# A change to a kernel

A Trainium2 kernel in raw Bass. Each change is traced through the code before it is run; then its result is given, and at the end why.

## The inputs

From the reference program:

~~~python
D_MODEL = 2048
BATCH = 1
SEQ = 256
DEPTH = 1
MLA_HEADS = 16
MLA_QK_DIM = 128
MLA_V_DIM = 128
MLA_Q_RANK = 512
MLA_KV_RANK = 256
IDX_HEADS = 16
IDX_DIM = 64
IDX_TOPK_MAX = 256
Q_BLOCK = 128
GLA_HEADS = 4
GLA_KEY_DIM = D_MODEL // 2
GLA_VAL_DIM = D_MODEL
GLA_GATE_RANK = 16
GLA_GATE_TAU = 16.0
GLA_CHUNK = 64
FFN_HIDDEN = -(-8 * D_MODEL // (3 * 256)) * 256
N_MIXERS = 2
DEEPNORM_ALPHA = (2 * DEPTH) ** 0.25
DEEPNORM_BETA = (8 * DEPTH) ** -0.25
NORM_EPS = 1e-5
kernel_name = "hybrid_dsa_gla_deepnorm"
_drawn_inputs = setup_inputs
def setup_inputs(seed: int = 0) -> dict:
    key = jax.random.key(seed)
    ks = iter(jax.random.split(key, 64))
    def nrm(shape, scale):
        return jax.random.normal(next(ks), shape, jnp.float32) * scale
    def gain(n):
        return 1.0 + nrm((n,), 0.02)
    D, F = D_MODEL, FFN_HIDDEN
    beta = DEEPNORM_BETA
    inp = {"x": nrm((BATCH, SEQ, D), 1.0)}
    inp["l0_w_in"] = nrm((D, MLA_Q_RANK + MLA_KV_RANK + IDX_DIM + IDX_HEADS), D ** -0.5)
    inp["l0_q_norm"] = gain(MLA_Q_RANK)
    inp["l0_kv_norm"] = gain(MLA_KV_RANK)
    inp["l0_w_uq"] = nrm((MLA_Q_RANK, MLA_HEADS * MLA_QK_DIM), MLA_Q_RANK ** -0.5)
    inp["l0_w_qidx"] = nrm((MLA_Q_RANK, IDX_HEADS * IDX_DIM), MLA_Q_RANK ** -0.5)
    inp["l0_w_uk"] = nrm((MLA_HEADS, MLA_QK_DIM, MLA_KV_RANK), MLA_KV_RANK ** -0.5)
    inp["l0_w_uv"] = nrm((MLA_HEADS, MLA_KV_RANK, MLA_V_DIM), MLA_KV_RANK ** -0.5)
    inp["l0_w_out"] = nrm((MLA_HEADS * MLA_V_DIM, D), beta * (MLA_HEADS * MLA_V_DIM) ** -0.5)
    inp["l0_ln1_g"] = gain(D)
    inp["l0_ln1_b"] = nrm((D,), 0.02)
    inp["l0_ffn_gate"] = nrm((D, F), D ** -0.5)
    inp["l0_ffn_up"] = nrm((D, F), D ** -0.5)
    inp["l0_ffn_down"] = nrm((F, D), beta * F ** -0.5)
    inp["l0_ln2_g"] = gain(D)
    inp["l0_ln2_b"] = nrm((D,), 0.02)
    inp["l1_w_in"] = nrm((D, 2 * GLA_KEY_DIM + 2 * GLA_VAL_DIM + GLA_GATE_RANK), D ** -0.5)
    inp["l1_w_gk_up"] = nrm((GLA_GATE_RANK, GLA_KEY_DIM), GLA_GATE_RANK ** -0.5)
    inp["l1_b_gk"] = nrm((GLA_KEY_DIM,), 0.1)
    inp["l1_head_norm"] = gain(GLA_VAL_DIM // GLA_HEADS)
    inp["l1_w_out"] = nrm((GLA_VAL_DIM, D), beta * GLA_VAL_DIM ** -0.5)
    inp["l1_ln1_g"] = gain(D)
    inp["l1_ln1_b"] = nrm((D,), 0.02)
    inp["l1_ffn_gate"] = nrm((D, F), D ** -0.5)
    inp["l1_ffn_up"] = nrm((D, F), D ** -0.5)
    inp["l1_ffn_down"] = nrm((F, D), beta * F ** -0.5)
    inp["l1_ln2_g"] = gain(D)
    inp["l1_ln2_b"] = nrm((D,), 0.02)
    return inp
def setup_inputs(seed=0):
    import zlib
    import numpy as np
    out = dict(_drawn_inputs(seed))
    spreads = {}
    factors = {'l0_q_norm': 5.219,
     'l0_kv_norm': 8.0,
     'l0_ln1_g': 2.674,
     'l0_ln1_b': 2.734,
     'l0_ln2_g': 2.791,
     'l0_ln2_b': 2.75}
    for name, (base, spread) in spreads.items():
        noise = np.random.default_rng([zlib.crc32(name.encode()), seed]).standard_normal(out[name].shape)
        drawn = base * np.exp(spread * noise) if base else spread * noise
        out[name] = __import__('jax').numpy.asarray(drawn.astype(out[name].dtype))
    for name, factor in factors.items():
        out[name] = (out[name] * factor).astype(out[name].dtype)
    return out
~~~

## The kernel

This version passes the check below. Parts that the changes do not touch are left out, as marked.

~~~python
from contextlib import ExitStack
import numpy as np
import concourse.bass as bass
from concourse import mybir
F32 = mybir.dt.float32
F32R = mybir.dt.float32r
ACT = mybir.ActivationFunctionType
ALU = mybir.AluOpType
AX = mybir.AxisListType
P = 128
D = 2048
S = 256
TOK = S // P
KD = D // P
Q_RANK = 512
KV_RANK = 256
IDX_DIM = 64
IDX_HEADS = 16
HEADS = 16
HD = 128
TOPK = min(256, S // 4)
FFN = 5632
KF = FFN // P
ALPHA = 2.0 ** 0.25
EPS = 1e-5
ATTN_SCALE = HD ** -0.5
IDX_SCALE = (IDX_HEADS ** -0.5) * (IDX_DIM ** -0.5)
W_IN = Q_RANK + KV_RANK + IDX_DIM + IDX_HEADS
KQ = Q_RANK // P
KV = KV_RANK // P
GH = 4
GROUPS = HEADS // GH
KEYS = S + P
MASKED = 1e30
NOT_CAUSAL = -3.0e38
TAKEN = -3.4e38
RAW_ELEMS = 2048
HALF = RAW_ELEMS // 2
RING = 4
R_IN = 0
X_BLOCKS = (0, 2)
IN_BLOCKS = (1, 3, 4, 5, 6, 7, 8, 9)
R_QIDX = 10
R_GROUP = 12
R_OUT = R_GROUP + 2 * GROUPS
R_FFN = R_OUT + KD
R_DOWN = R_FFN + 2 * KF
DOWN_K = (6, 5) * 4
X_HALVES = 2 * len(X_BLOCKS)
M_QIDX = 0
M_GROUP = M_QIDX + IDX_HEADS * IDX_DIM // P
M_PER_GROUP = 2 * GH + TOK
M_OUT = M_GROUP + GROUPS * M_PER_GROUP
M_DOWN = M_OUT + KD
def ring_index(v):
    x_before = sum(1 for b in X_BLOCKS for h in (0, 1) if 2 * b + h < v)
    return v - x_before
def layer_kernel(nc, a):
    ctx = ExitStack()
    with ctx:
        def sb(name, shape, dt=F32):
            return ctx.enter_context(nc.sbuf_tensor(name, shape, dt))
        def sem(name):
            return ctx.enter_context(nc.semaphore(name))
# ... lines 65 to 67 left out
        base_a = nc.sbuf_base
        act_t = sb("act_t", [P, KD, 2, S], F32R)
        base_r = nc.sbuf_base
        hid_t = sb("hid_t", [P, KF, 2, S], F32R)
# ... lines 72 to 79 left out
        ln1_gb = sb("ln1_gb", [P, 2, KD])
        def at(base):
            offset = [base]
            def place(name, shape, dt=F32):
                t = nc.alloc_sbuf_tensor_at(name, shape, dt, offset=offset[0])
                offset[0] += int(np.prod(shape[1:])) * 4
                return t
            return place
        place = at(base_a)
# ... lines 89 to 95 left out
        place = at(base_r)
        o_t = place("o_t", [P, HEADS, 2, S], F32R)
        PROJ = Q_RANK + KV_RANK + 2 * IDX_DIM + IDX_HEADS
# ... lines 99 to 102 left out
        qidx_t = place("qidx_t", [P, IDX_HEADS * IDX_DIM // P, S])
        relu = place("relu", [P, 2, KEYS])
        neg_s = place("neg_s", [P, 2, KEYS])
        prob = place("prob", [P, 2, KEYS])
        prob_t = place("prob_t", [P, 2, KEYS])
        sq = place("sq", [P, Q_RANK])
        rms_g = place("rms_g", [P, KQ + KV])
        place = at(base_a)
        ln_rows = place("ln_rows", [P, 4, D])
        ssq = small[:, 0:4]
        rms_v = small[:, 4:8]
        rstd4 = small[:, 8:12]
# ... lines 115 to 120 left out
        row_sum = sb("row_sum", [P, 2, TOK])
        row_inv = sb("row_inv", [P, 2, TOK])
        acc = ctx.enter_context(nc.psum_tensor("acc", [P, 4, 512], F32))
        tp = ctx.enter_context(nc.psum_tensor("tp", [P, 4, 512], F32))
        raw_full = [sem(f"raw_full{i}") for i in range(RING)]
        const_full = sem("const_full")
        rms_full = sem("rms_full")
        xn_full = sem("xn_full")
        rows_full = sem("rows_full")
        out_done = sem("out_done")
        hi_done = sem("hi_done")
        lo_done = sem("lo_done")
        pe_used = sem("pe_used")
        ident_done = sem("ident_done")
        in_full = sem("in_full")
        ssq_done = sem("ssq_done")
        rms_var = sem("rms_var")
        rms_sqrt = sem("rms_sqrt")
# ... lines 139 to 156 left out
        exp_done = sem("exp_done")
        inv_done = sem("inv_done")
        prob_done = sem("prob_done")
        pt_full = sem("pt_full")
        pt_done = sem("pt_done")
        pv_full = sem("pv_full")
        o_hi = sem("o_hi")
        o_lo = sem("o_lo")
# ... lines 165 to 181 left out
        ffn_hi = sem("ffn_hi")
        ffn_lo = sem("ffn_lo")
        x1_step = sem("x1_step")
# ... lines 185 to 191 left out
        def flat(name):
            return a[name].rearrange("n p e -> (n p) e")
        w_out_rows, w_gu_rows, w_down_rows = flat("w_out"), flat("w_gu"), flat("w_down")
        def used_out(tile, half):
            return (pe_used, KD + tile + 1) if half == 0 else (acc_full, M_OUT + tile + 1)
        def used_ffn(tile, j):
            return (pe_used, 2 * KD + 3 * tile + j + 1) if j < 3 else (ffn_full, tile + 1)
        def used_down(tile, j):
            return (pe_used, 2 * KD + 3 * KF + 7 * tile + j + 1) if j < 7 else (acc_full, M_DOWN + tile + 1)
        def used_static(v):
            if v < 2 * R_QIDX:
                return pe_used, sum(1 for b in IN_BLOCKS for h in (0, 1) if 2 * b + h <= v)
            if v < 2 * R_GROUP:
                return acc_full, 2 * (v - 2 * R_QIDX) + 2
            if v < 2 * R_OUT:
                g, j = divmod(v - 2 * R_GROUP, 4)
                return acc_full, M_GROUP + g * M_PER_GROUP + (2, 4, 8, 10)[j]
            return used_out(*divmod(v - 2 * R_OUT, 2))
        @block.sync
        def _(sp):
            def load(r, slot, dst_elems, src, first=False):
                if not first:
                    sp.wait_ge(lo_done, 2 * r - 6)
                sp.dma_start(raw[:, slot, 0:dst_elems], src).then_inc(raw_full[slot], 16)
            for r in range(R_QIDX):
                if r in X_BLOCKS:
                    load(r, r % RING, RAW_ELEMS, a["x_t"][X_BLOCKS.index(r)], first=r < RING)
                else:
                    load(r, r % RING, 2 * W_IN, a["w_in"][in_raw[r]], first=r < RING)
            for n in range(2):
                load(R_QIDX + n, (R_QIDX + n) % RING, RAW_ELEMS, a["w_qidx"][n])
            for g in range(GROUPS):
                r = R_GROUP + 2 * g
                load(r, r % RING, RAW_ELEMS, a["w_uq"][g])
                load(r + 1, (r + 1) % RING, RAW_ELEMS, a["w_ukv"][g])
                if g == 0:
                    sp.dma_start(xn[:], a["x"].rearrange("(t p) d -> p t d", p=P)).then_inc(xn_full, 16)
            with sp.Fori(0, KD // RING) as i:
                for j in range(RING):
                    load(R_OUT + i * RING + j, j, RAW_ELEMS, w_out_rows[bass.ds((i * RING + j) * P, P), :])
            with sp.Fori(0, KF // 2) as i:
                for j in range(RING):
                    load(R_FFN + i * RING + j, j, RAW_ELEMS, w_gu_rows[bass.ds((i * RING + j) * P, P), :])
            for n in range(RING):
                load(R_DOWN + n, n, 11 * P, a["w_down"][n])
            sp.wait_ge(ffn_full, KF)
            for n in range(4):
                row = a["ln_rows"][n:n + 1, :].broadcast_to([P, D])
                sp.dma_start(ln_rows[:, n, :], row).then_inc(rows_full, 16)
            with sp.Fori(1, KD) as i:
                for j in range(RING):
                    load(R_DOWN + i * RING + j, j, 11 * P, w_down_rows[bass.ds((i * RING + j) * P, P), :])
            for c in range(4):
                for t in range(TOK):
                    sp.wait_ge(y_done, 2 * c + t + 1)
                    sp.dma_start(a["out"][t * P:(t + 1) * P, c * 512:(c + 1) * 512],
                                 xn[:, t, c * 512:(c + 1) * 512]).then_inc(out_done, 16)
            sp.wait_ge(out_done, 16 * 8)
        @block.scalar
        def _(act):
            act.dma_start(ln1_gb[:], a["ln1_gb_t"]).then_inc(const_full, 16)
            def hi_static(v):
                r, half = divmod(v, 2)
                if half == 0:
                    act.wait_ge(raw_full[r % RING], 16 * (r // RING + 1))
                if r in X_BLOCKS:
                    k0 = 8 * X_BLOCKS.index(r) + 4 * half
                    src = raw[:, r % RING, half * HALF:(half + 1) * HALF].rearrange("p (k s) -> p k s", s=S)
                    act.activation(act_t[:, k0:k0 + 4, 0, :], src, ACT.Copy).then_inc(hi_done, 1)
                    return
                w = ring_index(v)
                if w >= RING:
                    prev = next(u for u in range(v) if ring_index(u) == w - RING and u // 2 not in X_BLOCKS)
                    act.wait_ge(*used_static(prev))
                n = W_IN if r < R_QIDX else HALF
                act.activation(w_hi[:, w % RING, 0:n], raw[:, r % RING, half * n:(half + 1) * n],
                               ACT.Copy).then_inc(hi_done, 1)
            def take_low(m):
                act.wait_ge(acc_full, m + 1)
                if m >= 2:
                    act.wait_ge(comb_done, m - 1)
                act.activation(low[:, m % 2, :], acc[:, m % 4, S:2 * S], ACT.Copy).then_inc(low_done, 1)
# ... lines 274 to 313 left out
            for h in range(IDX_HEADS):
# ... lines 315 to 317 left out
                act.activation(relu[:, h % 2, :], tp[:, h % 4, 0:KEYS], ACT.Relu,
                               scale=IDX_SCALE).then_inc(relu_done, 1)
            def piece(s):
                g, j = divmod(s, 4)
                m0 = M_GROUP + g * M_PER_GROUP
                if j < 3:
                    for m in {0: (0, 1), 1: (2, 3), 2: (4, 5, 6, 7)}[j]:
                        take_low(m0 + m)
                else:
                    for t in range(TOK):
                        m = m0 + 8 + t
                        act.wait_ge(acc_full, m + 1)
                        act.activation(v_n[:, g % 2, t, 0:S], acc[:, m % 4, 0:S], ACT.Copy)\
                           .then_inc(low_done, 1)
            for s in range(4):
                piece(s)
                hi_static(2 * R_GROUP + 4 + s)
            for s in range(HEADS + 2):
                if s + 4 < HEADS:
                    piece(s + 4)
                    hi_static(2 * R_GROUP + 8 + s)
                if s < HEADS:
                    for t in range(TOK):
                        act.wait_ge(min_done, 2 * s + t + 1)
                        cols = slice(0, P) if t == 0 else slice(P, KEYS)
                        act.activation(prob[:, s % 2, cols], neg_s[:, s % 2, cols], ACT.Exp, scale=-1.0,
                                       bias=row_min[:, s % 2, t:t + 1],
                                       accum_out=row_sum[:, s % 2, t:t + 1]).then_inc(exp_done, 1)
                if 1 <= s <= HEADS:
                    act.wait_ge(pt_full, s)
                    if s >= 3:
                        act.wait_ge(pv_full, s - 2)
                    act.activation(prob_t[:, (s - 1) % 2, :], tp[:, 2, 0:KEYS], ACT.Copy).then_inc(pt_done, 1)
                if s >= 2:
                    act.wait_ge(pv_full, s - 1)
                    act.activation(o_t[:, s - 2, 0, :], tp[:, 3, (s % 2) * S:(s % 2 + 1) * S], ACT.Copy)\
                       .then_inc(o_hi, 1)
            def hi_loop(used, raw_count, half, slot, n=HALF, first=None):
                first = half * n if first is None else first
                if half == 0:
                    act.wait_ge(raw_full[slot], 16 * raw_count)
                act.wait_ge(*used)
                act.activation(w_hi[:, (2 * slot + half) % RING, 0:n], raw[:, slot, first:first + n],
                               ACT.Copy).then_inc(hi_done, 1)
            def take_low_loop(m, bank, c):
                act.wait_ge(acc_full, m + 1)
                act.wait_ge(comb_done, m - 1)
                act.activation(low[:, c, :], acc[:, bank, S:2 * S], ACT.Copy).then_inc(low_done, 1)
            def out_tile(c, i):
                tile = RING * i + c
                for half in (0, 1):
                    hi_loop(used_out(tile - 2, half), R_OUT // RING + 1 + i, half, c)
                take_low_loop(M_OUT + tile - 2, (c - 2) % 4, c % 2)
# ... lines 371 to 386 left out
            def ffn_low_step(tile, c):
                act.wait_ge(ffn_full, tile + 1)
                act.activation(low[:], acc[:, 2 * c:2 * c + 2, S:2 * S], ACT.Copy).then_inc(ffn_low, 1)
            def ffn_silu_step(tile):
                act.wait_ge(ffn_comb, tile + 1)
                act.activation(sig[:], comb[:, 0, :], ACT.Silu).then_inc(ffn_sig, 1)
            def ffn_hi_step(tile):
                act.wait_ge(ffn_hid, tile + 1)
                act.activation(hid_flat[:, bass.ds(tile * 2 * S, S)], hid[:], ACT.Copy).then_inc(ffn_hi, 1)
            def ffn_tile(c, i, older=True):
                tile = 2 * i + c
                for j in range(4):
                    hi_loop(used_ffn(tile - 1, j), R_FFN // RING + 1 + i, j % 2, 2 * c + j // 2)
                    if j == 0 and older:
                        ffn_silu_step(tile - 2)
                    if j == 1 and older:
                        ffn_hi_step(tile - 2)
                ffn_low_step(tile - 1, 1 - c)
            ffn_tile(1, 0, older=False)
            with act.Fori(1, KF // 2) as i:
                ffn_tile(0, i)
                ffn_tile(1, i)
            def down_half(j, i):
                used = used_down(i, j - 4) if j >= 4 else \
                    used_ffn(KF - 1, j) if isinstance(i, int) and i == 0 else used_down(i - 1, j + 4)
                hi_loop(used, R_DOWN // RING + 1 + i, j % 2, j // 2,
                        n=DOWN_K[j] * P, first=(j % 2) * DOWN_K[0] * P)
# ... lines 414 to 423 left out
            def down_tile(c, i):
                for j in range(8):
                    down_half(j, 2 * i + c)
                    if j == 3:
                        take_low_loop(M_DOWN + 2 * i + c - 1, 1 - c, 1 - c)
# ... lines 429 to 442 left out
        def _(dve):
            def lo_static(v):
                r, half = divmod(v, 2)
                dve.wait_ge(hi_done, v + 1)
                if r in X_BLOCKS:
                    k0 = 8 * X_BLOCKS.index(r) + 4 * half
                    src = raw[:, r % RING, half * HALF:(half + 1) * HALF].rearrange("p (k s) -> p k s", s=S)
                    dve.tensor_tensor(act_t[:, k0:k0 + 4, 1, :], src, act_t[:, k0:k0 + 4, 0, :],
                                      ALU.subtract).then_inc(lo_done, 1)
                    return
                w = ring_index(v)
                n = W_IN if r < R_QIDX else HALF
                dve.tensor_tensor(w_lo[:, w % RING, 0:n], raw[:, r % RING, half * n:(half + 1) * n],
                                  w_hi[:, w % RING, 0:n], ALU.subtract).then_inc(lo_done, 1)
            def combine(m, dst):
                dve.wait_ge(low_done, m + 1)
                dve.tensor_tensor(dst, acc[:, m % 4, 0:S], low[:, m % 2, :], ALU.add).then_inc(comb_done, 1)
# ... lines 460 to 498 left out
            def piece(s):
                g, j = divmod(s, 4)
                m0 = M_GROUP + g * M_PER_GROUP
                if j < 2:
                    for n in range(2):
                        combine(m0 + 2 * j + n, q_t[:, g % 2, 2 * j + n, :])
                elif j == 2:
                    for n in range(GH):
                        combine(m0 + GH + n, k_t[:, g % 2, n, :])
                else:
                    for t in range(TOK):
                        m = m0 + 2 * GH + t
                        dve.wait_ge(low_done, m + 1)
                        dve.tensor_copy(v_n[:, g % 2, t, S:2 * S], acc[:, m % 4, S:2 * S]).then_inc(comb_done, 1)
            dve.wait_ge(score_masked, 2)
            for n in range(TOPK // 8):
# ... lines 515 to 517 left out
                for t, cols in blocks:
                    dve.max(top8[:, t, :], src[:, cols]).then_inc(top_step, 1)
                for t, cols in blocks:
                    dve.wait_ge(top_step, 4 * n + t + 1)
                    dve.match_replace(work[:, cols], top8[:, t, :], src[:, cols], TAKEN).then_inc(top_step, 1)
                if n % 2 == 0:
                    piece(n // 2)
# ... lines 525 to 528 left out
            dve.wait_ge(bias_raw, 1)
            dve.tensor_scalar(key_bias[:], key_bias[:], MASKED, None, ALU.mult).then_inc(bias_raw, 1)
            dve.wait_ge(bias_done, 2)
            for s in range(HEADS + 2):
                if s + 4 < HEADS:
                    piece(s + 4)
                    lo_static(2 * R_GROUP + 8 + s)
                if s < HEADS:
                    dve.wait_ge(qk_full, s + 1)
                    if s >= 2:
                        dve.wait_ge(exp_done, 2 * (s - 1))
                    dve.scalar_tensor_tensor(out=neg_s[:, s % 2, :], in0=tp[:, s % 2, 0:KEYS],
                                             scalar=-ATTN_SCALE, in1=key_bias[:], op0=ALU.mult,
                                             op1=ALU.add).then_inc(neg_done, 1)
                    dve.wait_ge(neg_done, s + 1)
                    for t, cols in blocks:
                        dve.tensor_reduce(row_min[:, s % 2, t:t + 1], neg_s[:, s % 2, cols], AX.X, ALU.min)\
                           .then_inc(min_done, 1)
                if s >= 2:
                    dve.wait_ge(o_hi, s - 1)
                    dve.tensor_tensor(o_t[:, s - 2, 1, :], tp[:, 3, (s % 2) * S:(s % 2 + 1) * S],
                                      o_t[:, s - 2, 0, :], ALU.subtract).then_inc(o_lo, 1)
                if s < HEADS:
                    dve.wait_ge(exp_done, 2 * s + 2)
                    dve.reciprocal(row_inv[:, s % 2, :], row_sum[:, s % 2, :]).then_inc(inv_done, 1)
                    dve.wait_ge(inv_done, s + 1)
                    for t, cols in blocks:
                        dve.tensor_scalar(prob[:, s % 2, cols], prob[:, s % 2, cols],
                                          row_inv[:, s % 2, t:t + 1], None, ALU.mult).then_inc(prob_done, 1)
            def lo_loop(v, half, slot, n=HALF, first=None):
                first = half * n if first is None else first
                dve.wait_ge(hi_done, v + 1)
                h = (2 * slot + half) % RING
                dve.tensor_tensor(w_lo[:, h, 0:n], raw[:, slot, first:first + n], w_hi[:, h, 0:n],
                                  ALU.subtract).then_inc(lo_done, 1)
            def combine_loop(m, bank, c):
                dve.wait_ge(low_done, m + 1)
                dve.tensor_tensor(comb[:, c % 2, :], acc[:, bank, 0:S], low[:, c % 2, :], ALU.add)\
                   .then_inc(comb_done, 1)
            def residual(n, bank, tile):
                col = bass.ds(tile * P, P)
                dve.wait_ge(m_tp, n + 1)
                dve.scalar_tensor_tensor(out=xn[:, :, col], in0=xn[:, :, col], scalar=ALPHA,
                                         in1=tp[:, bank, 0:S].rearrange("p (t s) -> p t s", t=TOK),
                                         op0=ALU.mult, op1=ALU.add).then_inc(res_done, 1)
                dve.wait_ge(res_done, n + 1)
                for t in range(TOK):
                    dve.bn_stats(stats[:, t, bass.ds(tile * 6, 6)], xn[:, t, col]).then_inc(stat_done, 1)
            dve.wait_ge(xn_full, 16)
            def out_tile(c, i, with_residual=True):
                tile = RING * i + c
                for half in (0, 1):
                    lo_loop(2 * R_OUT + 2 * tile + half, half, c)
                combine_loop(M_OUT + tile - 2, (c - 2) % 4, c)
                if with_residual:
                    residual(tile - 3, (c - 3) % 4, tile - 3)
# ... lines 585 to 595 left out
            def row_stats(which):
                dve.wait_ge(stat_done, TOK * KD * which)
                for t in range(TOK):
                    dve.bn_aggr(mean_var[:, 2 * t:2 * t + 2], stats[:, t, :])\
                       .then_inc(aggr_done, 1)
                dve.wait_ge(aggr_done, TOK * which)
                dve.tensor_scalar(ln_v, mean_var[:, 1:4:2], EPS, None, ALU.add).then_inc(var_done, 1)
                dve.wait_ge(sqrt_done, which)
                dve.reciprocal(ln_r, ln_s).then_inc(rstd_done, 1)
                dve.wait_ge(rstd_done, which)
# ... lines 606 to 620 left out
            def ffn_combine(tile, c):
                dve.wait_ge(ffn_low, tile + 1)
                dve.tensor_tensor(comb[:], acc[:, 2 * c:2 * c + 2, 0:S], low[:], ALU.add).then_inc(ffn_comb, 1)
            def ffn_mul(tile):
                dve.wait_ge(ffn_sig, tile + 1)
                dve.tensor_tensor(hid[:], sig[:], comb[:, 1, :], ALU.mult).then_inc(ffn_hid, 1)
            def ffn_lo_step(tile):
                dve.wait_ge(ffn_hi, tile + 1)
                dve.tensor_tensor(hid_flat[:, bass.ds(tile * 2 * S + S, S)], hid[:],
                                  hid_flat[:, bass.ds(tile * 2 * S, S)], ALU.subtract).then_inc(ffn_lo, 1)
            def ffn_tile(c, i, older=True):
                tile = 2 * i + c
                for j in range(4):
                    lo_loop(2 * R_FFN + 4 * tile + j, j % 2, 2 * c + j // 2)
                    if j == 0 and older:
                        ffn_mul(tile - 2)
                    if j == 1 and older:
                        ffn_lo_step(tile - 2)
                ffn_combine(tile - 1, 1 - c)
            ffn_tile(1, 0, older=False)
            with dve.Fori(1, KF // 2) as i:
                ffn_tile(0, i)
                ffn_tile(1, i)
            def down_half(j, i):
                lo_loop(2 * R_DOWN + 8 * i + j, j % 2, j // 2, n=DOWN_K[j] * P, first=(j % 2) * DOWN_K[0] * P)
# ... lines 646 to 655 left out
            def down_tile(c, i):
                prev = 2 * i + c - 1
                for j in range(8):
                    down_half(j, 2 * i + c)
                    if j == 3:
                        combine_loop(M_DOWN + prev, 1 - c, 1 - c)
                    if j == 6:
                        residual(KD + prev, 1 - c, prev)
            dve.wait_ge(x1_step, 16)
            down_tile(1, 0)
            with dve.Fori(1, KD // 2) as i:
                down_tile(0, i)
                down_tile(1, i)
            combine_loop(M_DOWN + KD - 1, 1, 1)
            residual(2 * KD - 1, 1, KD - 1)
            row_stats(2)
            dve.scalar_tensor_tensor(out=ln_nmr, in0=mean_var[:, 0:4:2], scalar=-1.0, in1=ln_r,
                                     op0=ALU.mult, op1=ALU.mult).then_inc(nmr_done, 1)
            for c in range(4):
                for t in range(TOK):
                    part = xn[:, t, c * 512:(c + 1) * 512]
                    dve.wait_ge(y_norm, 2 * c + t + 1)
                    dve.tensor_tensor(part, part, ln_rows[:, 2, c * 512:(c + 1) * 512], ALU.mult)\
                       .then_inc(y_gain, 1)
        @block.gpsimd
        def _(pool):
            pool.dma_start(rms_g[:], a["rms_g_t"]).then_inc(rms_full, 16)
            pool.memset(ident[:], 0.0).then_inc(ident_done, 1)
            pool.wait_ge(ident_done, 1)
            pool.affine_select(out=ident[:], in_=ident[:], compare_op=ALU.not_equal, fill=1.0, base=0,
                               pattern=[[-1, P]], channel_multiplier=1).then_inc(ident_done, 1)
            blocks = ((0, slice(0, P), P), (1, slice(P, KEYS), S))
            pool.wait_ge(score_step, 2 * IDX_HEADS)
            for t, cols, n in blocks:
                pool.affine_select(out=score[:, cols], in_=score[:, cols], compare_op=ALU.is_ge,
                                   fill=NOT_CAUSAL, base=t * P, pattern=[[-1, n]], channel_multiplier=1)\
                    .then_inc(score_masked, 1)
            pool.wait_ge(bias_raw, 2)
            for t, cols, n in blocks:
                pool.affine_select(out=key_bias[:, cols], in_=key_bias[:, cols], compare_op=ALU.is_ge,
                                   fill=MASKED, base=t * P, pattern=[[-1, n]], channel_multiplier=1)\
                    .then_inc(bias_done, 1)
            vals = (low, comb)
            for k in range(KD):
                pool.wait_ge(xt_hi, k + 1)
                pool.wait_ge(xt_val, k + 1)
                pool.tensor_tensor(act_t[:, k, 1, :], vals[(k // 2) % 2][:, k % 2, :], act_t[:, k, 0, :],
                                   ALU.subtract).then_inc(xt_lo, 1)
            pool.wait_ge(rows_full, 64)
            n = 0
            for c in range(4):
                for t in range(TOK):
                    part = xn[:, t, c * 512:(c + 1) * 512]
                    pool.tensor_tensor(part, part, ln_rows[:, 0, c * 512:(c + 1) * 512], ALU.mult)\
                        .then_inc(x1_step, 1)
                    n += 1
                    pool.wait_ge(x1_step, n)
                    pool.tensor_tensor(part, part, ln_rows[:, 1, c * 512:(c + 1) * 512], ALU.add)\
                        .then_inc(x1_step, 1)
                    n += 1
            for c in range(4):
                for t in range(TOK):
                    part = xn[:, t, c * 512:(c + 1) * 512]
                    pool.wait_ge(y_gain, 2 * c + t + 1)
                    pool.tensor_tensor(part, part, ln_rows[:, 3, c * 512:(c + 1) * 512], ALU.add)\
                        .then_inc(y_done, 1)
        @block.tensor
        def _(pe):
            def pair(bank, w, e0, rhs, start, stop):
                wh = w_hi[:, w, e0:e0 + P]
                wl = w_lo[:, w, e0:e0 + P]
                if start:
                    pe.matmul(acc[:, bank, :], wh, rhs, start=True, stop=False)
                    return pe.matmul(acc[:, bank, 0:S], wl, rhs[:, 0, :], start=False, stop=False,
                                     skip_group_check=True)
                pe.matmul(acc[:, bank, 0:S], wl, rhs[:, 0, :], start=False, stop=False, skip_group_check=True)
                return pe.matmul(acc[:, bank, :], wh, rhs, start=False, stop=stop)
            spans = ((0, 0, Q_RANK), (1, Q_RANK, W_IN))
            for k in range(KD):
# ... lines 735 to 737 left out
                for t in range(TOK):
                    for x_part, w_part in ((0, w_hi), (0, w_lo), (1, w_hi)):
                        for b, c0, c1 in spans:
                            last = pe.matmul(acc[:, 2 * t + b, 0:c1 - c0],
                                             act_t[:, k, x_part, t * P:(t + 1) * P], w_part[:, w, c0:c1],
                                             start=(k == 0 and x_part == 0 and w_part is w_hi),
                                             stop=(k == KD - 1 and x_part == 1))
                last.then_inc(pe_used, 1)
            pe.wait_ge(ident_done, 2)
            pe.wait_ge(proj_done, 8)
# ... lines 748 to 752 left out
            def project(v, tiles, kts, act_tiles, m0):
                w = ring_index(v) % RING
                pe.wait_ge(lo_done, v + 1)
                for n in range(tiles):
                    m = m0 + n
                    if m >= 4:
                        pe.wait_ge(comb_done, m - 3)
                    for k in range(kts):
                        last = pair(m % 4, w, (n * kts + k) * P, act_tiles[:, k, :, :], k == 0, k == kts - 1)
                    last.then_inc(acc_full, 1)
# ... lines 763 to 766 left out
            for h in range(IDX_HEADS):
# ... lines 768 to 771 left out
                for t, c0, n in ((0, 0, P), (1, P, S)):
                    last = pe.matmul(tp[:, h % 4, c0:c0 + n], qidx_t[rows, h // 2, t * P:(t + 1) * P],
                                     kidx_t[rows, 0:n], start=True, stop=True)
                last.then_inc(logits_full, 1)
            def piece(s):
                g, j = divmod(s, 4)
                m0 = M_GROUP + g * M_PER_GROUP
                v = 2 * R_GROUP + s
                if j < 2:
                    project(v, 2, KQ, cq_t, m0 + 2 * j)
                elif j == 2:
                    project(v, GH, KV, ckv_t, m0 + GH)
                else:
                    w = ring_index(v) % RING
                    pe.wait_ge(lo_done, v + 1)
                    for t in range(TOK):
                        m = m0 + 2 * GH + t
                        pe.wait_ge(comb_done, m - 3)
                        steps = [(k, x, wp) for k in range(KV) for x, wp in ((0, w_hi), (0, w_lo), (1, w_hi))]
                        for n, (k, x, wp) in enumerate(steps):
                            last = pe.matmul(acc[:, m % 4, :], ckv_t[:, k, x, t * P:(t + 1) * P],
                                             wp[:, w, k * 512:(k + 1) * 512], start=(n == 0),
                                             stop=(n == len(steps) - 1))
                        last.then_inc(acc_full, 1)
            for s in range(4):
                piece(s)
            pe.wait_ge(relu_done, IDX_HEADS)
            for s in range(HEADS + 2):
                if s + 4 < HEADS:
                    piece(s + 4)
                if s < HEADS:
                    g, h = divmod(s, GH)
                    pe.wait_ge(comb_done, M_GROUP + (g + 1) * M_PER_GROUP)
                    if s >= 2:
                        pe.wait_ge(neg_done, s - 1)
                    for t, c0, n in ((0, 0, P), (1, P, S)):
                        last = pe.matmul(tp[:, s % 2, c0:c0 + n], q_t[:, g % 2, h, t * P:(t + 1) * P],
                                         k_t[:, g % 2, h, 0:n], start=True, stop=True)
                    last.then_inc(qk_full, 1)
                if 1 <= s <= HEADS:
                    u = s - 1
                    pe.wait_ge(prob_done, 2 * u + 2)
                    if u >= 1:
                        pe.wait_ge(pt_done, u)
                    for n in range(KEYS // P):
                        last = pe.transpose(tp[:, 2, n * P:(n + 1) * P], prob[:, u % 2, n * P:(n + 1) * P],
                                            ident[:])
                    last.then_inc(pt_full, 1)
                if s >= 2:
                    u = s - 2
                    g, h = divmod(u, GH)
                    pe.wait_ge(pt_done, u + 1)
                    if u >= 1:
                        pe.wait_ge(o_lo, u)
                    c0 = (u % 2) * S
                    v_h = [v_n[:, g % 2, t, h * HD:(h + 1) * HD] for t in range(TOK)]
                    pe.matmul(tp[:, 3, c0:c0 + P], v_h[0], prob_t[:, u % 2, 0:P], start=True, stop=True)
                    pe.matmul(tp[:, 3, c0 + P:c0 + S], v_h[0], prob_t[:, u % 2, P:2 * P], start=True, stop=False)
                    pe.matmul(tp[:, 3, c0 + P:c0 + S], v_h[1], prob_t[:, u % 2, 2 * P:3 * P], start=False,
                              stop=True).then_inc(pv_full, 1)
            def turn(n, bank, c):
                for t in range(TOK):
                    last = pe.transpose(tp[:, bank, t * P:(t + 1) * P], comb[:, c, t * P:(t + 1) * P], ident[:])
                last.then_inc(m_tp, 1)
            pe.wait_ge(o_lo, HEADS)
            def out_tile(c, i, prev=True):
                tile = RING * i + c
                pe.wait_ge(comb_done, M_OUT + tile - 3)
                for half in (0, 1):
                    pe.wait_ge(lo_done, 2 * R_OUT + 2 * tile + half + 1)
                    for n in range(8):
                        k = 8 * half + n
                        last = pair(c, (2 * c + half) % RING, n * P, o_t[:, k, :, :], k == 0, k == KD - 1)
                    last.then_inc(*((pe_used, 1) if half == 0 else (acc_full, 1)))
                if prev:
                    pe.wait_ge(comb_done, M_OUT + tile)
# ... lines 848 to 871 left out
            def ffn_tile(c, i, first=False):
                tile = 2 * i + c
                if not (isinstance(i, int) and i == 0):
                    pe.wait_ge(ffn_comb, tile - 1)
                for j in range(4):
                    pe.wait_ge(lo_done, 2 * R_FFN + 4 * tile + j + 1)
                    for n in range(8):
                        k = 8 * (j % 2) + n
                        if first:
                            pe.wait_ge(xt_lo, k + 1)
                        last = pair(2 * c + j // 2, j, n * P, act_t[:, k, :, :], k == 0, k == KD - 1)
                    last.then_inc(*((pe_used, 1) if j < 3 else (ffn_full, 1)))
# ... lines 884 to 888 left out
            def down_tile(c, i, first=False, second=False):
                tile = 2 * i + c
                if first:
                    pe.wait_ge(ffn_comb, KF - 1)
                elif second:
                    pe.wait_ge(ffn_comb, KF)
                else:
                    pe.wait_ge(comb_done, M_DOWN + tile - 1)
                k = 0
                for j in range(8):
                    pe.wait_ge(lo_done, 2 * R_DOWN + 8 * tile + j + 1)
                    if first and j in (0, 7):
                        pe.wait_ge(ffn_lo, KF if j == 7 else KF - 2)
                    for n in range(DOWN_K[j]):
                        last = pair(c, j % RING, n * P, hid_t[:, k, :, :], k == 0, k == KF - 1)
                        k += 1
                    last.then_inc(*((pe_used, 1) if j < 7 else (acc_full, 1)))
                    if j == 2 and not first:
                        pe.wait_ge(comb_done, M_DOWN + tile)
                        if not second:
                            pe.wait_ge(res_done, KD + tile - 2)
                        turn(KD + tile - 1, 1 - c, 1 - c)
# ... lines 911 to 917 left out
_OUT = ((1, S, D), "float32")
def kernel(**inputs):
# ... lines 920 to 922 left out
    def k_tiles(m, cols):
        k, n = m.shape
        return m.reshape(k // P, P, n // cols, cols).transpose(2, 1, 0, 3).reshape(n // cols, P, -1)
# ... lines 926 to 947 left out
    for name, value in arrays.items():
        value = np.ascontiguousarray(value)
        feed["in_" + name] = value
        aps[name] = nc.dram_tensor("in_" + name, value.shape, mybir.dt.from_np(value.dtype),
                                   kind="ExternalInput").ap()
    aps["out"] = nc.dram_tensor("out_0", (S, D), F32, kind="ExternalOutput").ap()
# ... lines 954 to 957 left out
~~~

## The check

Each version is built for the chip and then run in the instruction-level simulator with its race detector on. The run must end, and the outputs must be finite and agree with the reference within bounds. A version can fail by a data race, a semaphore race, a deadlock, NaN or inf, wrong values, a read of memory that it has not written, or a refusal by the build. The simulator fills memory that was never written with NaN and refuses most reads of bytes that still belong to an earlier tile.

## Change 1, to the kernel above

~~~diff
--- before.py
+++ after.py
@@ -103,12 +103,12 @@
         qidx_t = place("qidx_t", [P, IDX_HEADS * IDX_DIM // P, S])
         relu = place("relu", [P, 2, KEYS])
         neg_s = place("neg_s", [P, 2, KEYS])
-        prob = place("prob", [P, 2, KEYS])
+        prob = place("prob", [P, 3, KEYS])
         prob_t = place("prob_t", [P, 2, KEYS])
         sq = place("sq", [P, Q_RANK])
         rms_g = place("rms_g", [P, KQ + KV])
-        place = at(base_a)
-        ln_rows = place("ln_rows", [P, 4, D])
+        ln1_rows = at(base_r + (KF * 2 * S - 2 * D) * 4)("ln1_rows", [P, 2, D])
+        ln2_rows = at(base_a)("ln2_rows", [P, 2, D])
         ssq = small[:, 0:4]
         rms_v = small[:, 4:8]
         rstd4 = small[:, 8:12]
@@ -126,13 +126,13 @@
         const_full = sem("const_full")
         rms_full = sem("rms_full")
         xn_full = sem("xn_full")
-        rows_full = sem("rows_full")
+        ln1_rows_full = sem("ln1_rows_full")
+        ln2_rows_full = sem("ln2_rows_full")
         out_done = sem("out_done")
         hi_done = sem("hi_done")
         lo_done = sem("lo_done")
         pe_used = sem("pe_used")
         ident_done = sem("ident_done")
-        in_full = sem("in_full")
         ssq_done = sem("ssq_done")
         rms_var = sem("rms_var")
         rms_sqrt = sem("rms_sqrt")
@@ -213,6 +213,10 @@
                 if not first:
                     sp.wait_ge(lo_done, 2 * r - 6)
                 sp.dma_start(raw[:, slot, 0:dst_elems], src).then_inc(raw_full[slot], 16)
+            def rows(dst, first, full):
+                for n in range(2):
+                    row = a["ln_rows"][first + n:first + n + 1, :].broadcast_to([P, D])
+                    sp.dma_start(dst[:, n, :], row).then_inc(full, 16)
             for r in range(R_QIDX):
                 if r in X_BLOCKS:
                     load(r, r % RING, RAW_ELEMS, a["x_t"][X_BLOCKS.index(r)], first=r < RING)
@@ -229,15 +233,15 @@
             with sp.Fori(0, KD // RING) as i:
                 for j in range(RING):
                     load(R_OUT + i * RING + j, j, RAW_ELEMS, w_out_rows[bass.ds((i * RING + j) * P, P), :])
+            sp.wait_ge(pv_full, HEADS)
+            rows(ln1_rows, 0, ln1_rows_full)
             with sp.Fori(0, KF // 2) as i:
                 for j in range(RING):
                     load(R_FFN + i * RING + j, j, RAW_ELEMS, w_gu_rows[bass.ds((i * RING + j) * P, P), :])
             for n in range(RING):
                 load(R_DOWN + n, n, 11 * P, a["w_down"][n])
             sp.wait_ge(ffn_full, KF)
-            for n in range(4):
-                row = a["ln_rows"][n:n + 1, :].broadcast_to([P, D])
-                sp.dma_start(ln_rows[:, n, :], row).then_inc(rows_full, 16)
+            rows(ln2_rows, 2, ln2_rows_full)
             with sp.Fori(1, KD) as i:
                 for j in range(RING):
                     load(R_DOWN + i * RING + j, j, 11 * P, w_down_rows[bass.ds((i * RING + j) * P, P), :])
@@ -332,25 +336,25 @@
             for s in range(4):
                 piece(s)
                 hi_static(2 * R_GROUP + 4 + s)
-            for s in range(HEADS + 2):
-                if s + 4 < HEADS:
-                    piece(s + 4)
-                    hi_static(2 * R_GROUP + 8 + s)
+            for s in range(HEADS + 3):
                 if s < HEADS:
                     for t in range(TOK):
                         act.wait_ge(min_done, 2 * s + t + 1)
                         cols = slice(0, P) if t == 0 else slice(P, KEYS)
-                        act.activation(prob[:, s % 2, cols], neg_s[:, s % 2, cols], ACT.Exp, scale=-1.0,
+                        act.activation(prob[:, s % 3, cols], neg_s[:, s % 2, cols], ACT.Exp, scale=-1.0,
                                        bias=row_min[:, s % 2, t:t + 1],
                                        accum_out=row_sum[:, s % 2, t:t + 1]).then_inc(exp_done, 1)
-                if 1 <= s <= HEADS:
-                    act.wait_ge(pt_full, s)
-                    if s >= 3:
-                        act.wait_ge(pv_full, s - 2)
-                    act.activation(prob_t[:, (s - 1) % 2, :], tp[:, 2, 0:KEYS], ACT.Copy).then_inc(pt_done, 1)
-                if s >= 2:
-                    act.wait_ge(pv_full, s - 1)
-                    act.activation(o_t[:, s - 2, 0, :], tp[:, 3, (s % 2) * S:(s % 2 + 1) * S], ACT.Copy)\
+                if s + 4 < HEADS:
+                    piece(s + 4)
+                    hi_static(2 * R_GROUP + 8 + s)
+                if 2 <= s < HEADS + 2:
+                    act.wait_ge(pt_full, s - 1)
+                    if s >= 4:
+                        act.wait_ge(pv_full, s - 3)
+                    act.activation(prob_t[:, s % 2, :], tp[:, 2, 0:KEYS], ACT.Copy).then_inc(pt_done, 1)
+                if s >= 3:
+                    act.wait_ge(pv_full, s - 2)
+                    act.activation(o_t[:, s - 3, 0, :], tp[:, 3, (s % 2) * S:(s % 2 + 1) * S], ACT.Copy)\
                        .then_inc(o_hi, 1)
             def hi_loop(used, raw_count, half, slot, n=HALF, first=None):
                 first = half * n if first is None else first
@@ -403,7 +407,11 @@
                         ffn_hi_step(tile - 2)
                 ffn_low_step(tile - 1, 1 - c)
             ffn_tile(1, 0, older=False)
-            with act.Fori(1, KF // 2) as i:
+            with act.Fori(1, KF // 4) as i:
+                ffn_tile(0, i)
+                ffn_tile(1, i)
+            act.wait_ge(x1_step, 16)
+            with act.Fori(KF // 4, KF // 2) as i:
                 ffn_tile(0, i)
                 ffn_tile(1, i)
             def down_half(j, i):
@@ -529,14 +537,12 @@
             dve.wait_ge(bias_raw, 1)
             dve.tensor_scalar(key_bias[:], key_bias[:], MASKED, None, ALU.mult).then_inc(bias_raw, 1)
             dve.wait_ge(bias_done, 2)
-            for s in range(HEADS + 2):
-                if s + 4 < HEADS:
-                    piece(s + 4)
-                    lo_static(2 * R_GROUP + 8 + s)
+            for s in range(HEADS + 3):
+                if 1 <= s <= HEADS:
+                    dve.wait_ge(exp_done, 2 * s)
+                    dve.reciprocal(row_inv[:, s % 2, :], row_sum[:, (s - 1) % 2, :]).then_inc(inv_done, 1)
                 if s < HEADS:
                     dve.wait_ge(qk_full, s + 1)
-                    if s >= 2:
-                        dve.wait_ge(exp_done, 2 * (s - 1))
                     dve.scalar_tensor_tensor(out=neg_s[:, s % 2, :], in0=tp[:, s % 2, 0:KEYS],
                                              scalar=-ATTN_SCALE, in1=key_bias[:], op0=ALU.mult,
                                              op1=ALU.add).then_inc(neg_done, 1)
@@ -544,17 +550,18 @@
                     for t, cols in blocks:
                         dve.tensor_reduce(row_min[:, s % 2, t:t + 1], neg_s[:, s % 2, cols], AX.X, ALU.min)\
                            .then_inc(min_done, 1)
-                if s >= 2:
-                    dve.wait_ge(o_hi, s - 1)
-                    dve.tensor_tensor(o_t[:, s - 2, 1, :], tp[:, 3, (s % 2) * S:(s % 2 + 1) * S],
-                                      o_t[:, s - 2, 0, :], ALU.subtract).then_inc(o_lo, 1)
-                if s < HEADS:
-                    dve.wait_ge(exp_done, 2 * s + 2)
-                    dve.reciprocal(row_inv[:, s % 2, :], row_sum[:, s % 2, :]).then_inc(inv_done, 1)
-                    dve.wait_ge(inv_done, s + 1)
+                if 1 <= s <= HEADS:
+                    dve.wait_ge(inv_done, s)
                     for t, cols in blocks:
-                        dve.tensor_scalar(prob[:, s % 2, cols], prob[:, s % 2, cols],
+                        dve.tensor_scalar(prob[:, (s - 1) % 3, cols], prob[:, (s - 1) % 3, cols],
                                           row_inv[:, s % 2, t:t + 1], None, ALU.mult).then_inc(prob_done, 1)
+                if s + 4 < HEADS:
+                    piece(s + 4)
+                    lo_static(2 * R_GROUP + 8 + s)
+                if s >= 3:
+                    dve.wait_ge(o_hi, s - 2)
+                    dve.tensor_tensor(o_t[:, s - 3, 1, :], tp[:, 3, (s % 2) * S:(s % 2 + 1) * S],
+                                      o_t[:, s - 3, 0, :], ALU.subtract).then_inc(o_lo, 1)
             def lo_loop(v, half, slot, n=HALF, first=None):
                 first = half * n if first is None else first
                 dve.wait_ge(hi_done, v + 1)
@@ -638,7 +645,11 @@
                         ffn_lo_step(tile - 2)
                 ffn_combine(tile - 1, 1 - c)
             ffn_tile(1, 0, older=False)
-            with dve.Fori(1, KF // 2) as i:
+            with dve.Fori(1, KF // 4) as i:
+                ffn_tile(0, i)
+                ffn_tile(1, i)
+            dve.wait_ge(x1_step, 16)
+            with dve.Fori(KF // 4, KF // 2) as i:
                 ffn_tile(0, i)
                 ffn_tile(1, i)
             def down_half(j, i):
@@ -661,7 +672,6 @@
                         combine_loop(M_DOWN + prev, 1 - c, 1 - c)
                     if j == 6:
                         residual(KD + prev, 1 - c, prev)
-            dve.wait_ge(x1_step, 16)
             down_tile(1, 0)
             with dve.Fori(1, KD // 2) as i:
                 down_tile(0, i)
@@ -669,13 +679,14 @@
             combine_loop(M_DOWN + KD - 1, 1, 1)
             residual(2 * KD - 1, 1, KD - 1)
             row_stats(2)
+            dve.wait_ge(ln2_rows_full, 32)
             dve.scalar_tensor_tensor(out=ln_nmr, in0=mean_var[:, 0:4:2], scalar=-1.0, in1=ln_r,
                                      op0=ALU.mult, op1=ALU.mult).then_inc(nmr_done, 1)
             for c in range(4):
                 for t in range(TOK):
                     part = xn[:, t, c * 512:(c + 1) * 512]
                     dve.wait_ge(y_norm, 2 * c + t + 1)
-                    dve.tensor_tensor(part, part, ln_rows[:, 2, c * 512:(c + 1) * 512], ALU.mult)\
+                    dve.tensor_tensor(part, part, ln2_rows[:, 0, c * 512:(c + 1) * 512], ALU.mult)\
                        .then_inc(y_gain, 1)
         @block.gpsimd
         def _(pool):
@@ -701,23 +712,24 @@
                 pool.wait_ge(xt_val, k + 1)
                 pool.tensor_tensor(act_t[:, k, 1, :], vals[(k // 2) % 2][:, k % 2, :], act_t[:, k, 0, :],
                                    ALU.subtract).then_inc(xt_lo, 1)
-            pool.wait_ge(rows_full, 64)
+            pool.wait_ge(ln1_rows_full, 32)
             n = 0
             for c in range(4):
                 for t in range(TOK):
                     part = xn[:, t, c * 512:(c + 1) * 512]
-                    pool.tensor_tensor(part, part, ln_rows[:, 0, c * 512:(c + 1) * 512], ALU.mult)\
+                    pool.tensor_tensor(part, part, ln1_rows[:, 0, c * 512:(c + 1) * 512], ALU.mult)\
                         .then_inc(x1_step, 1)
                     n += 1
                     pool.wait_ge(x1_step, n)
-                    pool.tensor_tensor(part, part, ln_rows[:, 1, c * 512:(c + 1) * 512], ALU.add)\
+                    pool.tensor_tensor(part, part, ln1_rows[:, 1, c * 512:(c + 1) * 512], ALU.add)\
                         .then_inc(x1_step, 1)
                     n += 1
+            pool.wait_ge(ln2_rows_full, 32)
             for c in range(4):
                 for t in range(TOK):
                     part = xn[:, t, c * 512:(c + 1) * 512]
                     pool.wait_ge(y_gain, 2 * c + t + 1)
-                    pool.tensor_tensor(part, part, ln_rows[:, 3, c * 512:(c + 1) * 512], ALU.add)\
+                    pool.tensor_tensor(part, part, ln2_rows[:, 1, c * 512:(c + 1) * 512], ALU.add)\
                         .then_inc(y_done, 1)
         @block.tensor
         def _(pe):
@@ -796,9 +808,7 @@
             for s in range(4):
                 piece(s)
             pe.wait_ge(relu_done, IDX_HEADS)
-            for s in range(HEADS + 2):
-                if s + 4 < HEADS:
-                    piece(s + 4)
+            for s in range(HEADS + 3):
                 if s < HEADS:
                     g, h = divmod(s, GH)
                     pe.wait_ge(comb_done, M_GROUP + (g + 1) * M_PER_GROUP)
@@ -808,22 +818,24 @@
                         last = pe.matmul(tp[:, s % 2, c0:c0 + n], q_t[:, g % 2, h, t * P:(t + 1) * P],
                                          k_t[:, g % 2, h, 0:n], start=True, stop=True)
                     last.then_inc(qk_full, 1)
-                if 1 <= s <= HEADS:
-                    u = s - 1
+                if s + 4 < HEADS:
+                    piece(s + 4)
+                if 2 <= s < HEADS + 2:
+                    u = s - 2
                     pe.wait_ge(prob_done, 2 * u + 2)
                     if u >= 1:
                         pe.wait_ge(pt_done, u)
                     for n in range(KEYS // P):
-                        last = pe.transpose(tp[:, 2, n * P:(n + 1) * P], prob[:, u % 2, n * P:(n + 1) * P],
+                        last = pe.transpose(tp[:, 2, n * P:(n + 1) * P], prob[:, u % 3, n * P:(n + 1) * P],
                                             ident[:])
                     last.then_inc(pt_full, 1)
-                if s >= 2:
-                    u = s - 2
+                if s >= 3:
+                    u = s - 3
                     g, h = divmod(u, GH)
                     pe.wait_ge(pt_done, u + 1)
                     if u >= 1:
                         pe.wait_ge(o_lo, u)
-                    c0 = (u % 2) * S
+                    c0 = (s % 2) * S
                     v_h = [v_n[:, g % 2, t, h * HD:(h + 1) * HD] for t in range(TOK)]
                     pe.matmul(tp[:, 3, c0:c0 + P], v_h[0], prob_t[:, u % 2, 0:P], start=True, stop=True)
                     pe.matmul(tp[:, 3, c0 + P:c0 + S], v_h[0], prob_t[:, u % 2, P:2 * P], start=True, stop=False)
~~~

### Trace

1. The hunks in order.
 - `prob` grows from 2 to 3 slots. `prob_t`, `sq` and `rms_g` shift by 1536 bytes.
 - `ln_rows` at `base_a` splits into `ln1_rows` (tail of `hid_t`) and `ln2_rows` (`base_a`).
 - `rows_full` splits into two semaphores. `in_full` is removed.
 - SP gains helper `rows`. The LN1 rows load after `pv_full` reaches HEADS, before the FFN loads. The LN2 rows load after `ffn_full` reaches KF.
 - ACT: the head loop runs HEADS + 3 trips, exp comes first, `prob` uses `s % 3`, and transposes and PV are one head later.
 - ACT FFN loop splits at KF // 4 with a wait on `x1_step`.
 - DVE: reciprocal and scale move to the next trip, `piece` moves later, and `o_lo` is for head `s - 3`.
 - DVE FFN loop splits the same way. `x1_step` leaves the down phase, and `ln2_rows_full` is awaited before the final gain.
 - Pool: `ln1_rows_full` before x1, `ln2_rows_full` before the final bias.
 - PE: QK comes before `piece`, transposes are for `s - 2`, PV is for `s - 3`, `c0 = (s % 2) * S`.

2. `ln1_rows` address. `hid_t` has 44·2·256·4 = 90112 bytes; the offset is (22528 − 4096)·4 = 73728, and the length is 2·2048·4 = 16384. It ends at exactly 90112, inside `hid_t`. One tile of `hid_t` is 2048 bytes, so `ln1_rows` covers tiles 36 to 43. `o_t` takes bytes 0 to 32768, so the out projection does not meet it.

3. Can the load hit live attention scratch? Other `base_r` buffers may reach past 73728; the sizes on lines 99 to 102 are left out. The load waits `pv_full` ≥ 16. The last PV waited `pt_done` 16, which follows all transposes, which follow `prob_done` 32, hence all exps, reductions and `key_bias` reads. The only attention work still open is `o_hi`/`o_lo` for head 15, in `o_t` and PSUM. The wait covers the scratch. The 1536-byte growth sits below the end of `hid_t` unless the hidden lines are large; the visible items sum to about 57 KB (`o_t` 32768, `qidx_t` 8192, the four score buffers 13824, `sq` 2048, `rms_g` 24).

4. Can `hid_t` tiles overwrite `ln1_rows` early? ACT and DVE run i = 1..10, writing hid tiles up to 2·10 + 1 − 2 = 19, below 36. Both then wait `x1_step` 16, the last Pool read. At i = 11 the writes start at tile 20. Closed by `act.wait_ge(x1_step, 16)` and its DVE twin.

5. Does that wait deadlock? Pool needs `xt_lo`'s loop done and `ln1_rows_full` 32. SP issues those rows after the 16 w_out loads; the last needs `lo_done` of out tiles only. `pv_full` 16 is earlier still. Pool x1 needs nothing from FFN. PE may stall on `lo_done` meanwhile, with nobody behind it that Pool needs. Two DMAs give exactly 32, so the full count means both landed.

6. x1 now runs beside the first FFN tiles, where it used to follow `ffn_full` 44. Who else touches `xn` then? Printed DVE FFN lines use `comb`, `hid`, `low`, `acc`; ACT uses `sig`, `low`, `hid_flat`; PE uses `act_t`. Pool has waited `xt_hi` and `xt_val` 16. Lines 371 to 386, 606 to 620 and 848 to 871 are left out, so how the normalised x reaches `act_t` is not seen; `xt_val` for every k appears to follow the transposes of all columns. `residual(KD + prev, ...)` is the next printed writer, on DVE, behind the moved wait. No printed line conflicts.

7. `ln2_rows` lies on `act_t`. `sp.wait_ge(ffn_full, KF)` follows the last matmul reading `act_t`. The LN1 rows are no longer there. DVE waits `ln2_rows_full` 32 before the gain, and Pool before the bias. DVE index 0 is row 2, Pool index 1 is row 3, matching the old indices.

8. `in_full`: no printed line uses it; `last.then_inc(pe_used, 1)` serves the projection. A hidden use cannot be ruled out, but none is visible.

9. Head loop, first trips.
 - s=0: PE QK(0), piece(4). DVE neg(0), min, piece(4). ACT exp(0) into slot 0, piece(4).
 - s=1: DVE waits `exp_done` 2, reciprocal of `row_sum[0]` into `row_inv[1]`, neg(1), then waits `inv_done` 1 and scales slot 0 with `row_inv[1]`; `prob_done` 2.
 - s=2: PE transposes head 0 after `prob_done` 2; ACT waits `pt_full` 1 and writes `prob_t[0]`.
 - s=3: PE PV(0) after `pt_done` 1, reads `prob_t[0]`, writes half 1 of bank 3; ACT waits `pv_full` 1 and reads half `s % 2` = 1 into `o_t` head 0; DVE the same. The halves agree.

10. Is `prob` free on reuse? Exp(s) writes slot s % 3, last read by the transpose of head s − 3. At s=3, ACT already waited `pt_full` 1 in trip 2. In general trip s − 1 waited `pt_full` s − 2, heads up to s − 3. Two slots would have failed this; three close it.

11. Other reuse.
 - `prob_t[s % 2]` was head s − 4's; `pv_full` ≥ s − 3 covers it.
 - `neg_s` and `row_min`: DVE now waits `exp_done` 2s, stronger than the removed 2(s − 1).
 - `row_sum[s % 2]`: exp(s) follows `min_done` of trip s, issued after DVE waited `inv_done` s − 1 in trip s − 1, the reciprocal of head s − 2.
 - Bank s % 2: `neg_done` s − 1. Bank 2: `pt_done` u. Bank 3: `o_lo` u, after ACT's and DVE's reads, so no bank collision between engines.

12. `v_n` with PV one trip later. Group 2's V piece is piece(11) at s=7, writing `v_n[0]`, last read by PV(3), PE trip 6. ACT trip 6 waited `pv_full` 4. The margin is exactly one trip, and sufficient. For group 3: s=11, readers up to head 7, trip 10 waits `pv_full` 8. DVE's half follows ACT's `low_done`. `q_t[0]` is rewritten at s=4 by piece(8); DVE has waited `qk_full` 5. `k_t` comes later still.

13. Cycle check in trip s. PE QK(s) needs DVE trip s − 1's combines and neg(s − 2). DVE needs exp(s − 1) and QK(s). ACT exp(s) needs DVE's minima, issued before DVE `piece`. `piece` on PE needs `comb_done` m − 3; for the four K tiles, m − 4 are the Q tiles of trips s − 1 and s − 2. ACT's `take_low` needs `comb_done` m − 1, from DVE's piece of the same trip, whose earlier waits are met: `qk_full` s + 1 and `exp_done` 2s. Transpose needs DVE trip s − 1; PV needs ACT and DVE trip s − 1. Every wait points to an earlier point, so there is no cycle.

14. Ring: `hi_static(2 * R_GROUP + 8 + s)` at s needs the half used by piece(s + 4), which PE issues in trip s without needing that new half. Fine.

15. Last trips. s=16: DVE waits `exp_done` 32 and scales head 15. s=17: transpose 15, ACT `pt_full` 16, `pv_full` 14. s=18: PV(15), `pv_full` 16, `o_hi` 16, `o_lo` 16. PE then waits `o_lo` HEADS. The counts end as before.

16. Ranking: no fault is certain or shown possible. The riskiest new access is Pool's early in-place x1 on `xn`, closed by `xt_hi`/`xt_val` 16 before it and `x1_step` 16 after, with hidden lines between. Next is the `v_n` reuse, closed by `act.wait_ge(pv_full, s - 2)`. The forecast is a pass.

Verdict before the run: it passes the check (chance of passing: 87 in 100).

### Result

The version passed the check.

## Why change 1 passed

A near version failed with a data race:

~~~text
RaceCondition: Single-core race (core 0)
WRITE(hid_t) without proper synchronization with prior op READ(ln1_rows_68) which is Pool instruction #31, but this WRITE is only synchronized with Pool instructions through #28.
Prior Instruction I-2461 :  PL TensorTensor out=[dt.float32@xn_set+2048:[[4096, 128], [1, 512]]] in=[dt.float32@xn_set+2048:[[4096, 128], [1, 512]], dt.float32@ln1_rows_68_set:[[4096, 128], [1, 512]]] op=AluOpType.mult  update:S[x1_step]++1
Current Instruction I-995 : ACT Activation out=[dt.float32r@hid_t_set:R[Activation_tmp_993][[22528, 128], [1, 256]]] in=[dt.float32@hid_set:[[256, 128], [1, 256]], 0, 1, 0] func=ActivationFunctionType.Copy  update:S[ffn_hi]++1
~~~

From that version to this one:

~~~diff
--- before.py
+++ after.py
@@ -408,5 +408,9 @@
                 ffn_low_step(tile - 1, 1 - c)
             ffn_tile(1, 0, older=False)
-            with act.Fori(1, KF // 2) as i:
+            with act.Fori(1, KF // 4) as i:
+                ffn_tile(0, i)
+                ffn_tile(1, i)
+            act.wait_ge(x1_step, 16)
+            with act.Fori(KF // 4, KF // 2) as i:
                 ffn_tile(0, i)
                 ffn_tile(1, i)
@@ -642,5 +646,9 @@
                 ffn_combine(tile - 1, 1 - c)
             ffn_tile(1, 0, older=False)
-            with dve.Fori(1, KF // 2) as i:
+            with dve.Fori(1, KF // 4) as i:
+                ffn_tile(0, i)
+                ffn_tile(1, i)
+            dve.wait_ge(x1_step, 16)
+            with dve.Fori(KF // 4, KF // 2) as i:
                 ffn_tile(0, i)
                 ffn_tile(1, i)
@@ -665,5 +673,4 @@
                     if j == 6:
                         residual(KD + prev, 1 - c, prev)
-            dve.wait_ge(x1_step, 16)
             down_tile(1, 0)
             with dve.Fori(1, KD // 2) as i:
~~~

`ln1_rows` starts 73728 bytes into `hid_t`, and each FFN tile takes 2048 bytes, so it lies on tiles 36 to 43. Pool reads it while computing x1, now during the FFN phase, and ACT and DVE later write the same bytes through `hid_flat`.

The split keeps this right. Trips i = 1 to 10 of the first loop write at most tile 2·10 + 1 − 2 = 19. Then `act.wait_ge(x1_step, 16)` and `dve.wait_ge(x1_step, 16)` hold both engines until all 16 Pool steps are done, and trip 11 starts at tile 20. Pool does not depend on any FFN tile, so the wait cannot close a cycle.

The near version runs one loop to `KF // 2`, and its only printed `x1_step` wait outside Pool is on DVE before `down_tile(1, 0)`, after the loop. Its message pairs ACT's copy into `hid_t` with Pool's multiply, which in the code reads `ln1_rows[:, 0, ...]`; the message prints 512 elements with no offset, so the bytes read are those of tile 36. The ACT address is a register, so that the write is to tile 36 is likely, not printed. The rule comes from the message: a write needs an ordering after the earlier read, and this one was ordered only through Pool #28, while the read is #31. The same wait also stands before the down phase's `residual`, which rewrites `xn`.

The trace in hindsight. The forecast was right. Step 4 decided it, with step 2's address and step 5's lack of a cycle; the near version's message confirms that this overlap was the live risk. Step 16 ranked the early x1 on `xn` first and the `v_n` reuse next, and left this overlap out of its ranking, though the `x1_step` wait it cited is the same one.

The slot, bank and semaphore counts of steps 9 to 15 agree with the code.

Step 6 rested on left-out lines for how normalised x reaches `act_t` ("appears to follow"), step 8 on the absence of a printed `in_full`, and step 3 partly on hidden scratch sizes. The pass settles these for the simulator: the build found no missing name and no race was reported. It settles nothing about the chip.

To carry over. When a buffer is placed over the tail of an array that a loop fills, compute which trip first reaches those bytes and check that a wait on the buffer's last reader stands before that trip, not after the loop.
